# A change to a kernel

A Trainium2 kernel in Tile. Each change is traced through the code before it is run; then its result is given, and at the end why.

## The inputs

From the reference program:

~~~python
D_MODEL = 1024
BATCH = 1
SEQ = 1024
DEPTH = 1
CHUNK = 128
GM_GROUPS = 8
GM_WIDTH = 512
GM_GROUP_DIM = GM_WIDTH // GM_GROUPS
N_HEADS = 8
N_KV_HEADS = 2
HEAD_DIM = 64
Q_PER_KV = N_HEADS // N_KV_HEADS
Q_WIDTH = N_HEADS * HEAD_DIM
KV_WIDTH = N_KV_HEADS * HEAD_DIM
WINDOW = 128
BLOCK = 128
N_BRANCH = 2
D_FF = ((-(-8 * D_MODEL // 3) + 255) // 256) * 256
IN_WIDTH = 2 * GM_WIDTH + Q_WIDTH + 2 * KV_WIDTH + N_BRANCH * D_MODEL
N_MOD = 6
EPS = 1e-6
NEG_INF = -1e30
kernel_name = "hybrid_gmlp_swa_alibi_adaln_encoder"
_drawn_inputs = setup_inputs
def setup_inputs(seed: int = 0) -> dict:
    key = jax.random.key(seed)
    ks = jax.random.split(key, 20)
    f32 = jnp.float32
    def nrm(k, shape, scale):
        return jax.random.normal(k, shape, f32) * scale
    def gain(k, shape):
        return 1.0 + 0.02 * jax.random.normal(k, shape, f32)
    L, D = DEPTH, D_MODEL
    return {
        "x": nrm(ks[0], (BATCH, SEQ, D), 1.0),
        "c": nrm(ks[1], (BATCH, D), 1.0),
        "w_ada": nrm(ks[2], (L, D, N_MOD * D), 0.5 * D ** -0.5),
        "b_ada": nrm(ks[3], (L, N_MOD * D), 0.02),
        "norm1_g": gain(ks[4], (L, D)),
        "w_in": nrm(ks[5], (L, D, IN_WIDTH), D ** -0.5),
        "gm_v_g": gain(ks[6], (L, GM_WIDTH)),
        "gm_w_s": nrm(ks[7], (L, GM_GROUPS, CHUNK, CHUNK), CHUNK ** -0.5),
        "gm_b_s": gain(ks[8], (L, GM_GROUPS, CHUNK)),
        "q_norm_g": gain(ks[9], (L, HEAD_DIM)),
        "k_norm_g": gain(ks[10], (L, HEAD_DIM)),
        "attn_sink": nrm(ks[11], (L, N_HEADS), 0.5),
        "w_a": nrm(ks[12], (L, GM_WIDTH, D), GM_WIDTH ** -0.5),
        "w_b": nrm(ks[13], (L, Q_WIDTH, D), Q_WIDTH ** -0.5),
        "w_o": nrm(ks[14], (L, D, D), D ** -0.5),
        "norm2_g": gain(ks[15], (L, D)),
        "w_ffn_in": nrm(ks[16], (L, D, 2 * D_FF), D ** -0.5),
        "w_ffn_out": nrm(ks[17], (L, D_FF, D), D_FF ** -0.5),
    }
def setup_inputs(seed=0):
    import zlib
    import numpy as np
    out = dict(_drawn_inputs(seed))
    spreads = {}
    factors = {'b_ada': 2.792,
     'norm1_g': 8.0,
     'gm_v_g': 8.0,
     'gm_b_s': 8.0,
     'q_norm_g': 8.0,
     'k_norm_g': 8.0,
     'attn_sink': 8.0,
     'norm2_g': 8.0}
    for name, (base, spread) in spreads.items():
        noise = np.random.default_rng([zlib.crc32(name.encode()), seed]).standard_normal(out[name].shape)
        drawn = base * np.exp(spread * noise) if base else spread * noise
        out[name] = __import__('jax').numpy.asarray(drawn.astype(out[name].dtype))
    for name, factor in factors.items():
        out[name] = (out[name] * factor).astype(out[name].dtype)
    return out
~~~

## The kernel

This version passes the check below. Parts that the changes do not touch are left out, as marked.

~~~python
from contextlib import ExitStack
import concourse.bass as bass
import concourse.tile as tile
from concourse import mybir
from concourse.masks import make_identity
from concourse._compat import with_exitstack
F32 = mybir.dt.float32
F32R = mybir.dt.float32r
BF16 = mybir.dt.bfloat16
AF = mybir.ActivationFunctionType
ALU = mybir.AluOpType
AX = mybir.AxisListType
PSUM = bass.MemoryType.PSUM
P = 128
D = 1024
S = 1024
KT = D // P
HALF = 512
NT = HALF // P
# ... lines 20 to 23 left out
NH = 8
NKV = 2
QPK = NH // NKV
DFF = 2816
NF = DFF // P
EPS = 1e-6
NEG = -1e30
UNIT = 1024
FA, FB, FC = 2, 1, 4
@with_exitstack
def kernel_body(
    ctx: ExitStack,
# ... lines 36 to 51 left out
    w_gate: bass.AP,
    w_up: bass.AP,
    w_out: bass.AP,
    outT: bass.AP,
):
# ... lines 57 to 59 left out
        def __init__(self, eng):
            self.eng = eng
        def __getattr__(self, name):
            f = getattr(self.eng, name)
            def call(*args, **kw):
                ins = f(*args, **kw)
                if in_order[0]:
                    tc.keep_in_program_order(ins)
                return ins
            return call
    V, A, G, T = (Engine(e) for e in (nc.vector, nc.scalar, nc.gpsimd, nc.tensor))
    pool = lambda name, bufs=1, **kw: tc.tile_pool(name=name, bufs=bufs, **kw)
    const = ctx.enter_context(pool("const"))
    wpool = ctx.enter_context(pool("wpool", 3))
    hpool = ctx.enter_context(pool("hpool", 4))
    mid = ctx.enter_context(pool("mid", 8))
# ... lines 76 to 89 stand in the diff
    def stream(tag):
        return t2.tile([P, 512], F32, tag=tag, name=nm(tag), bufs=2)
    def midt(dt, shape):
        return mid.tile([P, 2048], dt, tag="mid", name=nm("mid")).rearrange(
            "p (a b) -> p a b", a=shape
        )
    def hid():
        return hpool.tile([P, 2048], F32R, tag="h", name=nm("h")).rearrange(
            "p (a b) -> p a b", a=4
        )
    def sm(n, name):
        return small.tile([P, n], F32, tag=name, name=nm(name))
    def load(dst, src):
        tc.keep_in_program_order(nc.sync.dma_start(dst, src))
    def store(dst, src):
        nc.gpsimd.dma_start(dst, src)
    def after(ins, prev):
        if prev is not None:
            tc.add_manual_dep(
                ins.ins, prev.ins.name,
                mybir.DependencyInfo(mybir.DependencyClass.NoSync, mybir.DependencyReason.DATA),
                reason="issue order")
        return ins
    def raw_unit(src):
        r = wpool.tile([P, UNIT], F32, tag="raw", name=nm("raw"))
        load(r, src)
        return r
    def unit(src, eng=None, raw=None):
        r = raw if raw is not None else raw_unit(src)
        h = wpool.tile([P, UNIT], F32R, tag="wh", name=nm("wh"))
        l = wpool.tile([P, UNIT], F32R, tag="wl", name=nm("wl"))
        A.copy(h, r)
        (eng or V).tensor_tensor(l, r, h.bitcast(F32), op=ALU.subtract)
        return h, l
    def mm3(out, a, b, first, last):
        T.matmul(out, a[0], b[0], start=first, stop=False)
        T.matmul(out, a[0], b[1], start=False, stop=False)
        T.matmul(out, a[1], b[0], start=False, stop=last)
# ... lines 128 to 134 left out
    V.tensor_scalar(zeros, ones, 0.0, None, op0=ALU.mult)
# ... lines 136 to 140 left out
    def load_cond():
        crow = wpool.tile([P, UNIT], F32, tag="raw", name="crow")[0:1, :]
# ... lines 143 to 145 left out
    def silu_rows(crow):
        pcs = [at_bank() for _ in range(2)]
        for i, pc in enumerate(pcs):
            T.matmul(pc, ones[0:1, :], crow[:, i * 512 : (i + 1) * 512], start=True, stop=True)
        return pcs
    def silu_cond(pcs):
        for i, pc in enumerate(pcs):
            A.activation(silu_c[:, i * 512 : (i + 1) * 512], pc, AF.Silu)
    mod = const.tile([P, 48], F32, tag="mod", name="mod")
    acc_mod = const.tile([P, 48], F32, tag="acc_mod", name="acc_mod")
    SH1, SC1, GT1, SH2, SC2, GT2 = (8 * i for i in range(6))
    def ada_dot(r, col):
        V.scalar_tensor_tensor(
            out=r, in0=r, scalar=1.0, in1=silu_c, op0=ALU.mult, op1=ALU.mult,
            accum_out=acc_mod[:, col : col + 1],
        )
    def ada_end(col, gain=None):
        o = mod[:, col : col + 1]
        if gain is None:
            V.tensor_scalar(o, acc_mod[:, col : col + 1], bada[:, col : col + 1],
                            0.5 if GT1 <= col < SH2 else 1.0, op0=ALU.add, op1=ALU.mult)
        else:
            V.scalar_tensor_tensor(
                out=o, in0=acc_mod[:, col : col + 1], scalar=badap[:, col : col + 1],
                in1=gain, op0=ALU.add, op1=ALU.mult,
            )
    def ada_pair(k):
        r = midt(F32, 2)
        load(r.rearrange("p a b -> p (a b)"), w_ada1[k])
        return r
    x1d = dram.tile([D, S], F32, tag="x1d", name="x1d")
    NP = NF // 2
    wS = dram.tile([NP, P, 4 * HALF], F32, tag="wS", name="wS")
    tA = dram.tile([NP, P, 4 * HALF], F32, tag="tA", name="tA")
    tB = dram.tile([NP, P, 4 * HALF], F32, tag="tB", name="tB")
    apool_ctx = ExitStack()
    apool = apool_ctx.enter_context(pool("apool"))
    attp = apool_ctx.enter_context(pool("attp", 6))
# ... lines 184 to 189 left out
    bias = apool.tile([P, NH, 384], BF16, tag="bias", name="bias")
    def attention_constants():
        load(rows, rowv.partition_broadcast(P))
        tc.keep_in_program_order(V.scalar_tensor_tensor(
            out=gqk, in0=gq, scalar=HD ** -0.5, in1=gk, op0=ALU.mult, op1=ALU.mult))
# ... lines 195 to 197 left out
        G.iota(d0, pattern=[[1, 384]], base=-P, channel_multiplier=-1,
               allow_small_or_imprecise_dtypes=True)
        V.tensor_scalar(d1, d0, -1.0, None, op0=ALU.mult)
        V.tensor_tensor(d0, d0, d1, op=ALU.max)
        V.tensor_scalar(d1, d0, float(P), NEG, op0=ALU.is_gt, op1=ALU.mult)
# ... lines 203 to 211 left out
        T.matmul(bank, zero, one.unsqueeze(1).to_broadcast([P, 4, P]), start=True, stop=False)
# ... lines 213 to 239 left out
        V.scalar_tensor_tensor(out=dst, in0=src, scalar=mod[:, sc + k : sc + k + 1], in1=rb,
                               op0=ALU.mult, op1=ALU.mult)
        A.activation(hH, dst, AF.Identity, bias=shift)
        V.scalar_tensor_tensor(out=hL, in0=dst, scalar=shift, in1=hH.bitcast(F32),
                               op0=ALU.add, op1=ALU.subtract)
    def split(src, dh, dl, eng=None):
        A.copy(dh, src)
        (eng or V).tensor_tensor(dl, src, dh.bitcast(F32), op=ALU.subtract)
# ... lines 248 to 276 left out
    def k_transpose(i, kds):
        n = len(kds)
        pt = at_bank()
        for h in range(NKV):
            for a, kd in enumerate(kds):
                o = (h * n + a) * P
                T.transpose(pt[:, o : o + P], kd[:, h].rearrange("p a b -> p (a b)"), ident)
        src = pt[:, : NKV * n * P].rearrange("p (h t) -> p h t", h=NKV)
        cols = slice(i * P, (i + n) * P)
        A.copy(kbuf[:, 0, :, cols], src)
        V.tensor_tensor(kbuf[:, 1, :, cols], src, kbuf[:, 0, :, cols].bitcast(F32), op=ALU.subtract)
    def q_norm(q):
        qq = tmp()
        A.activation(qq, q, AF.Square)
        ms = sm(NH, "qms")
        V.tensor_reduce(out=ms, in_=qq.rearrange("p (h d) -> p h d", d=HD), axis=AX.X, op=ALU.add)
        V.tensor_scalar(ms, ms, 1.0 / HD, EPS, op0=ALU.mult, op1=ALU.add)
        r = sm(NH, "qrs")
        G.tensor_tensor(r, ms, nhalf[:, :NH], op=ALU.pow)
        return r
    def q_scale(q, r):
        q3 = q.rearrange("p (h d) -> p h d", d=HD)
        V.tensor_tensor(q3, q3, r.unsqueeze(2).to_broadcast([P, NH, HD]), op=ALU.mult)
        out = []
        for g in range(2):
            qg = q3[:, g * 4 : g * 4 + 4, :]
            qhl = attp.tile([P, 512], F32R, tag="pt", name=nm("qhl"), bufs=6)
            q4 = qhl.rearrange("p (h a d) -> p h a d", a=2, d=HD)
            split(qg, q4[:, :, 0, :], q4[:, :, 1, :])
            out.append(qhl)
        return out
    def q_transpose(qhls, qdst):
        for g, qhl in enumerate(qhls):
            pt = at_bank()
            for j in range(4):
                T.transpose(pt[:, j * P : (j + 1) * P].bitcast(F32R),
                            qhl[:, j * P : (j + 1) * P], identr)
            A.copy(qdst[:, g * 4 : g * 4 + 4, :], pt.rearrange("p (h t) -> p h t", t=P))
# ... lines 315 to 319 left out
    def scores(b, koff, kv, qs):
        lo, nsb, c0 = window(b, koff)
        n = nsb * P
        kc = slice(lo * P, lo * P + n)
        mx = sm(QPK, "mx")
        lbs = []
        for j in range(QPK):
            h = kv * QPK + j
            ps = at_bank()
            T.matmul(ps[:, :n], qs[:, h, :], kbuf[:, 0, kv, kc], start=True, stop=False)
            T.matmul(ps[:, :n], qs[:, h, :], kbuf[:, 1, kv, kc], start=False, stop=True)
            lb = attp.tile([P, 384], F32, tag="lb", name=nm("lb"), bufs=8)[:, :n]
            V.tensor_tensor_reduce(
                out=lb, in0=ps[:, :n], in1=bias[:, h, c0 : c0 + n], op0=ALU.add,
                op1=ALU.max, scale=1.0, scalar=-3.0e38, accum_out=mx[:, j : j + 1],
            )
            lbs.append(lb)
        hs = slice(kv * QPK, (kv + 1) * QPK)
        nmx = sm(QPK, "nmx")
        V.scalar_tensor_tensor(out=nmx, in0=mx, scalar=-1.0, in1=nsink[:, hs],
                               op0=ALU.mult, op1=ALU.min)
        es = sm(QPK, "es")
        V.tensor_tensor(es, sinkb[:, hs], nmx, op=ALU.add)
        return lbs, nmx, es
    def exps(lbs, nmx, es):
        den = sm(QPK, "den")
        for j in range(QPK):
            act[0] = after(A.activation(lbs[j], lbs[j], AF.Exp, bias=nmx[:, j : j + 1],
                                        accum_out=den[:, j : j + 1]), act[0])
        act[0] = after(A.activation(es, es, AF.Exp), act[0])
        return den
    def normalise(lbs, es, den):
        V.tensor_tensor(den, den, es, op=ALU.add)
        V.reciprocal(den, den)
        for j in range(QPK):
            V.tensor_scalar(lbs[j], lbs[j], den[:, j : j + 1], None, op0=ALU.mult)
    def transposed(lbs):
        pts = []
        for c in range(0, lbs[0].shape[-1], P):
            pt = at_bank()
            for j in range(QPK):
                T.transpose(pt[:, j * P : (j + 1) * P], lbs[j][:, c : c + P], ident)
            pH = attp.tile([P, 512], F32R, tag="pt", name=nm("pH"), bufs=6)
            pL = attp.tile([P, 512], F32R, tag="pt", name=nm("pL"), bufs=6)
            split(pt, pH, pL)
            pts.append((pH, pL))
        return pts
    def values(b, koff, kv, pts, vts, i, oH, oL):
        lo = window(b, koff)[0]
        po = at_bank()
        for sb, pt in enumerate(pts):
            vt = vts[lo + sb]
            for e in range(2):
                T.matmul(po, vt[:, kv, :], pt[e], start=sb + e == 0,
                         stop=sb == len(pts) - 1 and e == 1)
        rows = slice(kv * HD, (kv + 1) * HD)
        rest = slice((1 - kv) * HD, (2 - kv) * HD)
        o = stream("xs")[rows, :]
        A.copy(o, po[rest, :])
# ... lines 379 to 384 stand in the diff
    h2m = []
    h_next = []
    early = []
    sums = []
    ada_queue = (
        [(GT1 + i, None) for i in range(8)]
        + [(SC2 + i, g2c[:, i : i + 1]) for i in range(8)]
        + [(SH2 + i, None) for i in range(8)]
        + [(GT2 + i, None) for i in range(8)]
    )
    def ada_next(n):
        for _ in range(n):
            if ada_queue:
                col, gain = ada_queue.pop(0)
                ada_dot(raw_unit(w_ada2[col - GT1]), col)
                ada_end(col, gain)
    def x_rows(hf, k):
        return xT[k * P : (k + 1) * P, hf * HALF : (hf + 1) * HALF]
    def half(hf):
        base = hf * NT
        koff = 0 if hf == 0 else NT - 1
        if hf == 0:
            in_order[0] = True
            xt = [midt(F32, 1) for _ in range(3)]
            xt = [xt[k // 3][:, 0, k % 3 * 640 : (k % 3 + 1) * 640] for k in range(KT)]
            hl4 = midt(F32R, 16)
# ... lines 411 to 416 left out
            wq0, wk0 = raw_unit(w_q[0]), raw_unit(w_kv[0])
            cond = silu_rows(crow)
            ss = ss_tile()
            sqs = [midt(F32, 1)[:, 0, :] for _ in range(3)]
            for k in range(KT):
                sq = sqs[k // 3][:, k % 3 * 640 : (k % 3 + 1) * 640]
                A.activation(sq, xt[k], AF.Square)
# ... lines 424 to 430 left out
            wq = unit(None, G, wq0)
# ... lines 432 to 434 left out
            rb = ss_tile()
            A.copy(rb[:, :HALF], spread(rcol[0], NT))
            V.tensor_copy(rb[:, HALF:], spread(rcol[0][:, NT : NT + 1], 1))
            wk = unit(None, G, wk0)
# ... lines 439 to 442 left out
        nkv = NT + 1 - 2 * hf
        qps = [mm_bank() for _ in range(NT)]
        kbk = [at_bank() for _ in range(3)]
        if hf == 0:
# ... lines 447 to 451 left out
        for k in range(KT):
            if hf == 0:
                x = xt[k]
                h4 = hl4[:, k, :]
                sh = mod[:, SH1 + k : SH1 + k + 1]
                if k < KT - 1:
                    r = ada_pair(k + 1)
                V.scalar_tensor_tensor(out=x, in0=x, scalar=mod[:, SC1 + k : SC1 + k + 1], in1=rb,
                                       op0=ALU.mult, op1=ALU.mult)
                ada_end(SH1 + k)
                A.activation(hH[k // 4][:, k % 4, :], x[:, :HALF], AF.Identity, bias=sh)
                A.activation(h4, x[:, HALF:], AF.Identity, bias=sh)
                A.activation(x[:, HALF:], x[:, HALF:], AF.Identity, bias=sh)
                G.tensor_tensor(hl4[:, KT + k, :], x[:, HALF:], h4.bitcast(F32), op=ALU.subtract)
                if k < KT - 1:
                    ada_dot(r[:, 0, :], SC1 + k + 1)
                V.scalar_tensor_tensor(out=hL[k // 4][:, k % 4, :], in0=x[:, :HALF], scalar=sh,
                                       in1=hH[k // 4][:, k % 4, :].bitcast(F32),
                                       op0=ALU.add, op1=ALU.subtract)
# ... lines 471 to 473 left out
            elif k == 0:
                wq, wk = early.pop(0), early.pop(0)
            if k == 4:
                wk = unit(w_kv[1], V)
            if k % 2 == 1 and k < KT - 1:
                wq_next = unit(w_q[(k + 1) // 2], G)
            sts = [(hH[k // 4][:, k % 4, t * P : (t + 1) * P], hL[k // 4][:, k % 4, t * P : (t + 1) * P])
                   for t in range(NT)]
            ksts = sts + [(hl4[:, k, :], hl4[:, KT + k, :])] if hf == 0 else sts[1:]
            oq, ok = (k % 2) * 512, (k % 4) * 256
            q_parts = [(qps[t], sts[t], wq, oq, 512, True, True) for t in range(NT)]
            k_parts = [(kps[t], ksts[t], wk, ok, 256, hf == 1 or t == 4, hf == 1 or t % 2 or t == 4)
# ... lines 486 to 510 left out
        kraw, banks = [], []
# ... lines 512 to 529 left out
        def prepare(eng=G):
            if srcs:
                units.append(unit(srcs.pop(0), eng))
# ... lines 533 to 580 left out
        kdt = mid.tile([P, 2048], F32, tag="mid", name=nm("kd")).rearrange(
            "p (t h a d) -> p t h a d", h=NKV, a=2, d=HD)
# ... lines 583 to 603 left out
        work = [(i, kv) for i in range(NT) for kv in range(NKV)]
# ... lines 605 to 617 left out
        for t in range(NT):
            (A.copy if t % 2 else V.tensor_copy)(vgs[t], vps[t])
        den = exps(*sc)
        prepare(G)
        pts = None
        for s in range(nw):
# ... lines 624 to 630 left out
            if s == nw - 1:
                for vg in vgs:
                    act[0] = after(A.activation(vg, vg, AF.Gelu_apprx_tanh), act[0])
                for t, vg in enumerate(vgs):
                    V.tensor_tensor_reduce(
                        out=stream("hs"), in0=vg, in1=vg, op0=ALU.mult, op1=ALU.add,
                        scale=1.0, scalar=0.0, accum_out=vr[:, t : t + 1])
                V.tensor_scalar(vr, vr, 1.0 / GW, EPS, op0=ALU.mult, op1=ALU.add)
                G.tensor_tensor(vr, vr, nhalf[:, :NT], op=ALU.pow)
            if s:
                i, kv = work[s - 1]
                values(base + i, koff, kv, pts, vts, i, oH, oL)
            if s == nw - 1:
                for vg in vgs:
                    V.tensor_tensor(vg, vg, vgain, op=ALU.mult)
# ... lines 646 to 648 left out
        for t, vg in enumerate(vgs):
            cs = slice(t * HD, (t + 1) * HD)
            v3 = vg.rearrange("p (g d) -> p g d", d=HD)
            A.activation(vH[:, :, cs], v3, AF.Identity, scale=vr[:, t : t + 1])
            V.scalar_tensor_tensor(
                out=vL[:, :, cs], in0=v3, scalar=vr[:, t : t + 1], in1=vH[:, :, cs].bitcast(F32),
                op0=ALU.mult, op1=ALU.subtract)
            if t == 1:
                i, kv = work[-1]
                values(base + i, koff, kv, pts, vts, i, oH, oL)
                fill(99)
        for t in range(NT):
            act[0] = after(A.activation(ut[:, t, :], ut[:, t, :], AF.Gelu_apprx_tanh), act[0])
        prepare()
        ws = units[8]
        for gp in range(GROUPS // 2):
            pg = at_bank()
            for e in range(2):
                g = 2 * gp + e
                wc = slice(g * P, (g + 1) * P)
                mm3(pg[:, e * 256 : (e + 1) * 256], (ws[0][:, wc], ws[1][:, wc]),
                    (vH[:, g, :], vL[:, g, :]), True, True)
            for e in range(2):
                g = 2 * gp + e
                uu = ut[:, :, g * HD : (g + 1) * HD]
                V.scalar_tensor_tensor(
                    out=uu, in0=pg[:, e * 256 : (e + 1) * 256].rearrange("p (n d) -> p n d", d=HD),
                    scalar=bsT[:, g : g + 1], in1=uu, op0=ALU.add, op1=ALU.mult,
                )
        def gate_act(pg):
            sg = tmp()
            A.activation(sg, pg, AF.Tanh, scale=0.5)
            return sg
        sgs = [gate_act(pg) for pg in gates0]
        prepare()
        for ct in range(4):
            pt = at_bank()
            for t in range(NT):
                T.transpose(pt[:, t * P : (t + 1) * P], ut[:, t, ct * P : (ct + 1) * P], ident)
# ... lines 688 to 690 left out
        for d in range(KT):
            if d % 4 == 0:
                mH[d // 4] = midt(F32R, 4)
                mL[d // 4] = midt(F32R, 4)
            ms = []
            in_order[0] = d < 2
            if d > 1:
                wg2 = unit(w_gb[d])
                wab = unit(w_ab[d], G)
                wg1 = unit(w_ga[d])
# ... lines 701 to 703 left out
            for (wg, o, br) in ((wg2, 512, (oH, oL)), (wg1, 0, (gH, gL))):
                sg = gate_act(gate(wg)) if d > 1 else sgs.pop(0)
                pb = mm_bank()
                for k in range(4):
                    kc = slice(o + k * P, o + (k + 1) * P)
                    mm3(pb, (wab[0][:, kc], wab[1][:, kc]),
                        (br[0][:, k, :], br[1][:, k, :]), k == 0, k == 3)
                V.scalar_tensor_tensor(out=sg, in0=sg, scalar=1.0, in1=pb, op0=ALU.add, op1=ALU.mult)
                ms.append(sg)
            G.tensor_tensor(ms[0], ms[0], ms[1], op=ALU.add)
            split(ms[0], mH[d // 4][:, d % 4, :], mL[d // 4][:, d % 4, :])
            in_order[0] = False
            if d > 1:
                ada_next(2 + hf)
            if hf == 0:
                xk = stream("hs")
                load(xk, x_rows(1, d))
                if d == 0:
                    ssn = ss_tile()[:, :HALF]
# ... lines 723 to 728 stand in the diff
        else:
            h2[0] = dst
            x1B.extend([midt(F32, 4), midt(F32, 4)])
            h2m.extend([midt(F32, 4), midt(F32, 4)])
        ss = ss_tile()[:, :HALF]
        wo_next = unit(w_o[0])
        for d in range(KT):
            wo = wo_next
            if d < KT - 1:
# ... lines 738 to 743 stand in the diff
            load(xr, x_rows(hf, d))
            pw = mm_bank()
            for k in range(KT):
                kc = slice(k * P, (k + 1) * P)
                mm3(pw, (wo[0][:, kc], wo[1][:, kc]),
                    (mH[k // 4][:, k % 4, :], mL[k // 4][:, k % 4, :]), k == 0, k == KT - 1)
            if d == 0:
                rb = spread(rcol[1 + hf], NT)
            hi, lo = (t[d // 4][:, d % 4, :] for t in dst)
            modulate(xk, rb, d, SC1 if hf == 0 else SC2, SH1 if hf == 0 else SH2, hi, lo,
                     xk if hf == 0 else h2m[d // 4][:, d % 4, :])
            x1 = tmp() if hf == 0 else x1B[d // 4][:, d % 4, :]
            V.scalar_tensor_tensor(out=x1, in0=pw, scalar=mod[:, GT1 + d : GT1 + d + 1], in1=xr,
                                   op0=ALU.mult, op1=ALU.add)
            sumsq(x1, d == 0, ss)
            store(x1d[d * P : (d + 1) * P, hf * HALF : (hf + 1) * HALF], x1)
        if hf == 0:
            col_rstd(ss, NT, rcol[2])
# ... lines 762 to 776 stand in the diff
    def dma(dst, src):
        nc.sync.dma_start(dst, src)
    def wtiles(n=UNIT):
        h = wpool.tile([P, UNIT], F32R, tag="wh", name=nm("wh"))
# ... lines 781 to 798 stand in the diff
                SS[f] = mid.tile([P, 2048], F32, tag="mid", name=nm("ws"))
                s = SS[f]
                V.tensor_tensor(s[:, Q : 2 * Q], r[:, :Q], r[:, Q:], op=ALU.add)
                V.scalar_tensor_tensor(out=s[:, :Q], in0=s[:, Q : 2 * Q], scalar=-1.0, in1=g[:, :Q],
                                       op0=ALU.mult, op1=ALU.subtract)
            elif u == 2:
                s = SS[f]
                V.tensor_tensor(s[:, 2 * Q : 3 * Q], g[:, :Q], r[:, :Q], op=ALU.add)
                V.tensor_tensor(s[:, 3 * Q :], g[:, Q:], s[:, :Q], op=ALU.subtract)
            return
# ... lines 809 to 852 stand in the diff
        elif i == 5:
            v = keep[f, "v"]
            V.tensor_tensor(v, c, v, op=ALU.add)
            A.activation(v, v, AF.Silu)
        else:
            if t == 0:
                hidden[e] = [mid.tile([P, 2048], F32, tag="mid", name=nm("hid")) for _ in range(2)]
            o = hidden[e][0]
            V.scalar_tensor_tensor(out=o[:, 2 * t * Q : (2 * t + 1) * Q], in0=a, scalar=-1.0,
                                   in1=keep[f, "s"], op0=ALU.mult, op1=ALU.mult)
            V.scalar_tensor_tensor(out=o[:, (2 * t + 1) * Q : (2 * t + 2) * Q], in0=keep[f, "c"],
                                   scalar=-1.0, in1=keep[f, "v"], op0=ALU.mult, op1=ALU.mult)
    def hidden_sums(f):
        e, t = divmod(f, 2)
        o, n = hidden[e]
        b = [o[:, i * Q : (i + 1) * Q] for i in range(4)]
        d = [n[:, i * Q : (i + 1) * Q] for i in range(4)]
        if t == 0:
            V.tensor_tensor(d[0], b[0], b[1], op=ALU.subtract)
            return
        V.scalar_tensor_tensor(out=d[1], in0=d[0], scalar=-1.0, in1=b[3], op0=ALU.mult,
                               op1=ALU.subtract)
        V.tensor_tensor(d[2], b[3], b[1], op=ALU.subtract)
        V.scalar_tensor_tensor(out=d[3], in0=d[1], scalar=-1.0, in1=b[2], op0=ALU.mult,
                               op1=ALU.subtract)
        store(tA[e], o)
# ... lines 879 to 1003 stand in the diff
        def finish(i, d, bank):
            gt = mod[:, GT2 + d : GT2 + d + 1]
            if i == 0:
                A.copy(c1[:, d, :], bank)
            elif i == 1:
                o = acc[0][0][:, d, :]
                V.scalar_tensor_tensor(out=o, in0=bank, scalar=gt, in1=o, op0=ALU.mult, op1=ALU.add)
                put(0, 0, d)
            elif i == 2:
                V.tensor_tensor(e7[:, d, :], bank, c1[:, d, :], op=ALU.add)
            elif i == 3:
                V.tensor_tensor(e4[:, d, :], bank, c1[:, d, :], op=ALU.add)
                o = acc[0][1][:, d, :]
                V.scalar_tensor_tensor(out=o, in0=c1[:, d, :], scalar=gt, in1=o, op0=ALU.mult,
                                       op1=ALU.add)
            elif i == 4:
                V.tensor_tensor(e4[:, d, :], e4[:, d, :], bank, op=ALU.subtract)
            elif i == 5:
                for hf, x in enumerate((e4, e7)):
                    V.tensor_tensor(x[:, d, :], bank, x[:, d, :], op=ALU.add)
            else:
                o = acc[0][1][:, d, :]
                V.scalar_tensor_tensor(out=o, in0=bank, scalar=gt, in1=o, op0=ALU.mult, op1=ALU.add)
                put(0, 1, d)
        def second_row(d):
            for hf, x in enumerate((e4, e7)):
                o = acc[1][hf][:, d, :]
                V.scalar_tensor_tensor(out=o, in0=x[:, d, :], scalar=ngt[:, d : d + 1], in1=o,
                                       op0=ALU.mult, op1=ALU.add)
# ... lines 1033 to 1055 stand in the diff
            if i == 6 and e < 4:
                second_row(e)
def _layout(inputs):
    import numpy as np
    def ft(w):
        k, n = w.shape
        return w.reshape(k // 128, 128, n // 128, 128).transpose(2, 1, 0, 3).reshape(n // 128, 128, k)
    def tm(w, kk):
        k, n = w.shape
        return w.reshape(k // 128 // kk, kk, 128, n).transpose(0, 2, 1, 3).reshape(-1, 128, kk * n)
    def col(v):
        return v.reshape(-1, 128).T
    a = {k: np.asarray(v) for k, v in inputs.items()}
    x = a["x"][0]
    xt = x.T
    w_in = a["w_in"][0]
    w_b = a["w_b"][0].reshape(2, 4, 64, 1024).transpose(1, 0, 2, 3).reshape(512, 1024)
    w_f = a["w_ffn_in"][0]
    ada = a["w_ada"][0].T.reshape(6, 8, 128, 1024)
    out = {
        "xT": xt,
        "c": a["c"][0],
        "cols": np.concatenate([col(a["b_ada"][0]), col(a["norm1_g"][0]), col(a["norm2_g"][0]),
                                a["gm_b_s"][0].T], axis=1),
# ... lines 1080 to 1092 left out
        "w_gate": ft(w_f[:, :2816]),
        "w_up": ft(w_f[:, 2816:]),
        "w_out": a["w_ffn_out"][0].reshape(22, 128, 1024),
    }
    return {k: np.ascontiguousarray(v) for k, v in out.items()}
def kernel(**inputs):
# ... lines 1099 to 1105 left out
    for name, a in _layout(inputs).items():
        arrays[f"in_{name}_dram"] = a
        args.append(nc.dram_tensor(f"in_{name}_dram", a.shape, _mybir.dt.from_np(a.dtype), kind="ExternalInput").ap())
    args.append(nc.dram_tensor("out_0_dram", (1024, 1024), _mybir.dt.float32, kind="ExternalOutput").ap())
# ... lines 1110 to 1113 left out
    return _np.ascontiguousarray(got.T)[None]
~~~

## The check

Each version is built for the chip and then run in the instruction-level simulator with its race detector on. The run must end, and the outputs must be finite and agree with the reference within bounds. A version can fail by a data race, a semaphore race, a deadlock, NaN or inf, wrong values, a read of memory that it has not written, or a refusal by the build. The simulator fills memory that was never written with NaN and refuses most reads of bytes that still belong to an earlier tile. Tile gives a tile its slot at its first write; tiles of one tag take their slots in the order in which the code first writes them, while other ready work may be reordered; a deadlock over slots is found when the kernel is built.

## Change 1, to the kernel above

~~~diff
--- before.py
+++ after.py
@@ -76,14 +76,18 @@
     t2 = ctx.enter_context(pool("t2", 4))
     small = ctx.enter_context(pool("small", 4))
     dram = ctx.enter_context(tc.tile_pool(name="dram", bufs=1, space=bass.MemoryType.DRAM))
-    psum = ctx.enter_context(pool("psum", 4, space=PSUM))
+    psum_ctx = ExitStack()
+    psum = psum_ctx.enter_context(pool("psum", 4, space=PSUM))
     n_names = [0]
     def nm(s):
         n_names[0] += 1
         return f"{s}_{n_names[0]}"
     def mm_bank():
         return psum.tile([P, 512], F32, tag="mm", name=nm("mm"))
+    spare = []
     def at_bank():
+        if spare:
+            return spare[0]()
         return psum.tile([P, 512], F32, tag="at", name=nm("at"))
     def tmp(dt=F32):
         return t2.tile([P, 512], dt, tag="t2", name=nm("t2"))
@@ -379,6 +383,23 @@
         V.tensor_tensor(o, po[rows, :], o, op=ALU.add)
         cols = slice(i * P, (i + 1) * P)
         split(o.rearrange("p (j t) -> p j t", t=P), oH[rows, :, cols], oL[rows, :, cols], G)
+    EARLY = 6
+    firsts, raw2 = {}, []
+    ffn_ctx = ExitStack()
+    fps = []
+    def open_ffn():
+        apool_ctx.close()
+        fp = ffn_ctx.enter_context(pool("ffn"))
+        fps.append(fp)
+        for part in range(2):
+            t = fp.tile([P, 2048], F32R, tag=f"b22{'hl'[part]}", name=nm("first"))
+            firsts[part] = t
+    def first_unit(i):
+        r = raw_unit(w_gate[EARLY - 2 + i])
+        h, l = (firsts[p][:, i * UNIT : (i + 1) * UNIT] for p in range(2))
+        A.copy(h, r)
+        V.tensor_tensor(l, r, h.bitcast(F32), op=ALU.subtract)
+        return h, l
     halo_v = {}
     x1B = []
     h2 = [None, None]
@@ -723,6 +744,9 @@
                 sumsq(xk, d == 0, ssn)
         if hf == 0:
             col_rstd(ssn, NT, rcol[1])
+        if hf == 1:
+            assert not ada_queue
+            open_ffn()
         dst = [[hid(), hid()], [hid(), hid()]]
         if hf == 0:
             h_next.extend(dst)
@@ -738,6 +762,13 @@
                 wo_next = unit(w_o[d + 1])
             elif hf == 0:
                 early.extend([unit(w_q[0], V), unit(w_kv[0], G)])
+            else:
+                early.extend([unit(w_gate[0], V), unit(w_gate[1], V)])
+                raw2.append(raw_unit(w_gate[2]))
+            if hf == 1 and d in (2, 4):
+                early.append(first_unit(d // 2 - 1))
+            if hf == 0 and d in (2, 5):
+                ada_next(1)
             xk = stream("hs")
             load(xk, x_rows(1, d) if hf == 0 else x1d[d * P : (d + 1) * P, :HALF])
             xr = stream("xs")
@@ -762,15 +793,16 @@
         sums.append(ss)
     half(0)
     half(1)
-    ada_next(99)
-    apool_ctx.close()
-    fp = ctx.enter_context(pool("ffn"))
+    psum_ctx.close()
+    fp = fps[0]
+    fpsum = ctx.enter_context(pool("fpsum", 1, space=PSUM))
     Q = HALF
+    def bank(i):
+        return fpsum.tile([P, 512], F32, tag=f"k{i}", name=nm(f"k{i}"))
     def fpt(name):
-        return fp.tile([P, 2048], F32R, tag=name, name=name).rearrange("p (a b) -> p a b", a=4)
+        return fp.tile([P, 2048], F32R, tag=name, name=nm(name)).rearrange("p (a b) -> p a b", a=4)
     B11, B21 = ((h2[0][0][q], h2[0][1][q]) for q in range(2))
-    B22, T1, T2 = ((fpt(f"{n}h"), fpt(f"{n}l")) for n in ("b22", "tt1", "tt2"))
-    T3, T4 = ((midt(F32R, 4), midt(F32R, 4)) for _ in range(2))
+    T1, T2 = ((fpt(f"{n}h"), fpt(f"{n}l")) for n in ("tt1", "tt2"))
     def split2(src, h, l):
         A.copy(h, src)
         V.tensor_tensor(l, src, h.bitcast(F32), op=ALU.subtract)
@@ -781,18 +813,20 @@
         l = wpool.tile([P, UNIT], F32R, tag="wl", name=nm("wl"))
         return h[:, :n], l[:, :n]
     RG, RU, SS, U = {}, {}, {}, {}
+    def gate_raw(f):
+        r = wpool.tile([P, UNIT], F32, tag="raw", name=nm("raw"))
+        dma(r, w_gate[f])
+        return r
     def load_gate(f):
         if f < NF:
-            RG[f] = wpool.tile([P, UNIT], F32, tag="raw", name=nm("raw"))
-            dma(RG[f], w_gate[f])
+            RG[f] = gate_raw(f)
+        else:
+            fetch(f - NF)
     def load_up(f):
         if f < NF:
             RU[f] = fp.tile([P, UNIT], F32, tag="ru", name=nm("ru"))
             dma(RU[f], w_up[f])
-    def prep(n, part):
-        f, u = divmod(n, 4)
-        if f >= NF:
-            return
+    def prep(f, u, part):
         g, r = RG[f], RU.get(f)
         if part == 0:
             if u == 1:
@@ -809,44 +843,46 @@
         src = r[:, Q:] if u == 3 else g
         if u in (1, 2):
             src = SS[f][:, (u - 1) * UNIT : u * UNIT]
-        U[n] = wtiles(UNIT if u < 3 else Q)
-        split2(src, *U[n])
+        U[f, u] = wtiles(UNIT if u < 3 else Q)
+        split2(src, *U[f, u])
         if u == 2:
             load_gate(f + 3)
         if u == 3:
             load_up(f + 1)
-    STEPS = ((0, 0, B11, "a", True), (0, 1, B21, "b", True), (1, 0, T2, "a", False),
-             (1, 1, T1, "c", True), (2, 0, T3, "a", False), (2, 1, B22, "c", False),
-             (3, 0, T4, "a", False))
+    STEPS = ((0, 0, "B11", "a", True), (0, 1, "B21", "b", True), (1, 0, "T2", "a", False),
+             (1, 1, "T1", "c", True), (2, 0, "T3", "a", False), (2, 1, "B22", "c", False),
+             (3, 0, "T4", "a", False))
+    BLK = {"B11": B11, "B21": B21, "T1": T1, "T2": T2}
     banks, keep, hidden = {}, {}, {}
     def product(f, i):
         u, part, t, b, first = STEPS[i]
+        t = BLK[t]
         if first:
-            banks[f, b] = mm_bank() if b == "a" else at_bank()
-        bank = banks[f, b]
-        w = U[4 * f + u]
+            banks[f, b] = bank({"a": f % 6, "b": 6 if f < EARLY else 6 + f % 2, "c": 6 + f % 2}[b])
+        o = banks[f, b]
+        w = U[f, u]
         for k in range(4):
             ks = slice(part * Q + k * P, part * Q + (k + 1) * P)
             h, l = w[0][:, ks], w[1][:, ks]
             x, y = t[0][:, k, :], t[1][:, k, :]
             for j, (p, q) in enumerate(((h, x), (h, y), (l, x))):
-                T.matmul(bank, p, q, start=first and k + j == 0, stop=k == 3 and j == 2,
+                T.matmul(o, p, q, start=first and k + j == 0, stop=k == 3 and j == 2,
                          skip_group_check=True)
     def evict(f, i):
         a, b, c = (banks.get((f, x)) for x in "abc")
         e, t = divmod(f, 2)
         if i == 0:
-            keep[f, "s"] = tmp()
+            keep[f, "s"] = stream("hs") if f in (4, 5) else tmp()
             A.copy(keep[f, "s"], a)
         elif i == 1:
             s = keep[f, "s"]
             V.tensor_tensor(s, b, s, op=ALU.add)
             A.activation(s, s, AF.Silu)
         elif i == 2:
-            keep[f, "v"] = tmp()
+            keep[f, "v"] = stream("xs")
             A.copy(keep[f, "v"], a)
         elif i == 3:
-            keep[f, "c"] = stream("hs")
+            keep[f, "c"] = stream("xs")
             A.copy(keep[f, "c"], c)
         elif i == 4:
             V.tensor_tensor(keep[f, "c"], a, keep[f, "c"], op=ALU.add)
@@ -879,125 +915,184 @@
         store(tB[e], n)
     wo_raw = {}
     def load_out(e):
-        if e < NP:
-            wo_raw[e] = mid.tile([P, 2048], F32, tag="mid", name=nm("wo"))
-            for t in range(2):
-                dma(wo_raw[e][:, t * UNIT : (t + 1) * UNIT], w_out[2 * e + t])
-    def out_sums(e):
+        wo_raw[e] = mid.tile([P, 2048], F32, tag="mid", name=nm("wo"))
+        for t in range(2):
+            dma(wo_raw[e][:, t * UNIT : (t + 1) * UNIT], w_out[2 * e + t])
+    def out_sums(e, part):
         w = wo_raw[e]
         a11, a21, a12, a22 = (w[:, i * Q : (i + 1) * Q] for i in range(4))
-        G.tensor_tensor(a22, a21, a22, op=ALU.add)
-        G.tensor_tensor(a21, a11, a21, op=ALU.add)
-        G.tensor_tensor(a11, a22, a11, op=ALU.add)
-        G.tensor_tensor(a12, a11, a12, op=ALU.add)
+        if part == 0:
+            V.tensor_tensor(a22, a21, a22, op=ALU.add)
+            V.tensor_tensor(a21, a11, a21, op=ALU.add)
+            return
+        V.tensor_tensor(a11, a22, a11, op=ALU.add)
+        V.tensor_tensor(a12, a11, a12, op=ALU.add)
         store(wS[e], w)
-    def second_half(rb, k):
-        m1, m2 = h2m[0][:, k, :], h2m[1][:, k, :]
-        sh1, sh2 = (mod[:, SH2 + k + 4 * q : SH2 + k + 4 * q + 1] for q in range(2))
-        x = [tmp(), stream("hs")]
-        for q in range(2):
-            V.scalar_tensor_tensor(out=x[q], in0=x1B[q][:, k, :],
-                                   scalar=mod[:, SC2 + k + 4 * q : SC2 + k + 4 * q + 1],
-                                   in1=rb, op0=ALU.mult, op1=ALU.mult)
-        d = stream("xs")
-        V.tensor_tensor(d, m1, x[0], op=ALU.subtract)
-        A.copy(T1[0][:, k, :], d)
-        V.tensor_tensor(T1[1][:, k, :], d, T1[0][:, k, :].bitcast(F32), op=ALU.subtract)
-        t = x[0]
-        V.scalar_tensor_tensor(out=t, in0=x[1], scalar=sh2, in1=d, op0=ALU.add, op1=ALU.add)
-        A.copy(T2[0][:, k, :], t)
-        V.tensor_tensor(T2[1][:, k, :], t, T2[0][:, k, :].bitcast(F32), op=ALU.subtract)
-        A.activation(B22[0][:, k, :], x[1], AF.Identity, bias=sh2)
-        V.scalar_tensor_tensor(out=B22[1][:, k, :], in0=x[1], scalar=sh2,
-                               in1=B22[0][:, k, :].bitcast(F32), op0=ALU.add, op1=ALU.subtract)
-        V.scalar_tensor_tensor(out=m1, in0=t, scalar=sh1, in1=m1, op0=ALU.subtract,
-                               op1=ALU.subtract)
-        V.scalar_tensor_tensor(out=m2, in0=t, scalar=sh2, in1=m2, op0=ALU.subtract,
-                               op1=ALU.subtract)
-    EARLY = 3
-    order = [(f, 0) for f in range(EARLY)]
-    order += [(f, u) for f in range(NF) for u in range(1 if f < EARLY else 0, 4)]
-    steps = [(f, i) for f in range(EARLY) for i in range(2)]
-    steps += [(f, i) for f in range(NF) for i in range(2 if f < EARLY else 0, 7)]
+    X0, X1 = x1B
+    SHA = lambda k: mod[:, SH2 + k : SH2 + k + 1]
+    chain = []
+    def scaled(x, k, col, rb):
+        V.scalar_tensor_tensor(out=x[:, k, :], in0=x[:, k, :], scalar=mod[:, SC2 + col : SC2 + col + 1],
+                               in1=rb, op0=ALU.mult, op1=ALU.mult)
+    def low(src, t, k):
+        V.tensor_tensor(t[1][:, k, :], src, t[0][:, k, :].bitcast(F32), op=ALU.subtract)
+    def t1_sum(k):
+        V.tensor_tensor(X0[:, k, :], h2m[0][:, k, :], X0[:, k, :], op=ALU.subtract)
+        A.copy(T1[0][:, k, :], X0[:, k, :])
+    def t2_sum(k):
+        V.scalar_tensor_tensor(out=X0[:, k, :], in0=X1[:, k, :], scalar=SHA(k + 4),
+                               in1=X0[:, k, :], op0=ALU.add, op1=ALU.add)
+        A.copy(T2[0][:, k, :], X0[:, k, :])
+    def t34_sum(q, k):
+        m = h2m[q][:, k, :]
+        V.scalar_tensor_tensor(out=m, in0=X0[:, k, :], scalar=SHA(k + 4 * q), in1=m,
+                               op0=ALU.subtract, op1=ALU.subtract)
+        A.copy(BLK[("T3", "T4")[q]][0][:, k, :], m)
+    def b22_low(k):
+        t = BLK["B22"]
+        V.scalar_tensor_tensor(out=t[1][:, k, :], in0=X1[:, k, :], scalar=SHA(k + 4),
+                               in1=t[0][:, k, :].bitcast(F32), op0=ALU.add, op1=ALU.subtract)
+    def b22_high(k):
+        A.activation(BLK["B22"][0][:, k, :], X1[:, k, :], AF.Identity, bias=SHA(k + 4))
+    def chain_12(rb):
+        for k in range(4):
+            chain.append(lambda k=k: scaled(X0, k, k, rb))
+            chain.append(lambda k=k: t1_sum(k))
+            chain.append(lambda k=k: scaled(X1, k, k + 4, rb))
+            if k:
+                chain.append(lambda k=k: low(X0[:, k - 1, :], T2, k - 1))
+            chain.append(lambda k=k: low(X0[:, k, :], T1, k))
+            chain.append(lambda k=k: t2_sum(k))
+        chain.append(lambda: low(X0[:, 3, :], T2, 3))
+    def chain_rest():
+        def new_block(name):
+            if name == "B22":
+                BLK[name] = (fpt("b22h"), fpt("b22l"))
+                for k in range(4):
+                    b22_high(k)
+            else:
+                BLK[name] = (midt(F32R, 4), midt(F32R, 4))
+        for name, q in (("T3", 0), ("B22", None), ("T4", 1)):
+            for k in range(4):
+                if q is None:
+                    chain.append(lambda k=k: (k or new_block("B22"), b22_low(k)))
+                    continue
+                chain.append(lambda k=k, q=q, name=name: (k or new_block(name), t34_sum(q, k)))
+                if k:
+                    chain.append(lambda k=k, q=q, name=name:
+                                 low(h2m[q][:, k - 1, :], BLK[name], k - 1))
+            if q is not None:
+                chain.append(lambda q=q, name=name: low(h2m[q][:, 3, :], BLK[name], 3))
+    def run_chain(n):
+        for _ in range(n):
+            if chain:
+                chain.pop(0)()
+    order = [(f, u) for f in range(NF) for u in range(1 if f < EARLY else 0, 4)]
+    steps = [(f, i) for f in range(NF) for i in range(2 if f < EARLY else 0, 7)]
     place = {fu: n for n, fu in enumerate(order)}
     parts = [(fu, p) for fu in order for p in range(2)]
     done = [0]
     def prepare(to, n=99):
         while n and done[0] < min(len(parts), 2 * to + 2):
             (f, u), p = parts[done[0]]
-            prep(4 * f + u, p)
+            prep(f, u, p)
             done[0] += 1
             n -= 1
+    def out_row(e, t, d):
+        return w_out[2 * e + t][:, d * Q : (d + 1) * Q]
+    def blk(x, i):
+        return lambda e: x[e][:, i * Q : (i + 1) * Q]
+    OUT = (
+        (lambda e: out_row(e, 0, 0), blk(tA, 0), 1, True),
+        (lambda e: out_row(e, 1, 0), blk(tA, 2), 1, False),
+        (blk(wS, 1), blk(tB, 2), 0, True),
+        (lambda e: out_row(e, 1, 1), blk(tB, 3), 0, False),
+        (blk(wS, 3), blk(tB, 0), 1, True),
+        (blk(wS, 0), blk(tB, 1), 1, False),
+        (blk(wS, 2), blk(tA, 3), 1, False),
+    )
+    work = [(i, e) for i in range(7) for e in range(NP)]
+    raws, ready = {}, {}
+    outp = []
+    def fetch(n):
+        if n < len(work):
+            i, e = work[n]
+            if outp:
+                r = outp[0].tile([P, UNIT], F32, tag="raw2", name=nm("raw2"))
+            else:
+                r = wpool.tile([P, UNIT], F32, tag="raw", name=nm("raw"))
+            raws[n] = r
+            dma(r[:, :Q], OUT[i][0](e))
+            dma(r[:, Q:], OUT[i][1](e))
+    def split_step(n):
+        if n < len(work):
+            ready[n] = wtiles()
+            split2(raws[n], *ready[n])
     with tc.manual_schedule():
-        for f in range(EARLY):
-            load_gate(f)
+        U[4, 0], U[5, 0], U[0, 0], U[1, 0] = early
+        g3 = gate_raw(3)
+        load_gate(0)
         load_up(0)
-        prepare(1)
         product(0, 0)
+        U[2, 0] = wtiles()
+        split2(raw2[0], *U[2, 0])
+        spare.append(lambda: bank(7))
         col_rstd(sums[1], NT, rcol[3])
         evict(0, 0)
+        load_gate(1)
         product(0, 1)
+        evict(0, 1)
+        U[3, 0] = wtiles()
+        split2(g3, *U[3, 0])
+        load_gate(2)
+        product(1, 0)
         rb = spread(rcol[3], NT)
-        evict(0, 1)
-        second_half(rb, 0)
-        prepare(2)
-        for k, (f, i) in enumerate(((1, 0), (1, 1), (2, 0))):
+        evict(1, 0)
+        prepare(0, 1)
+        chain_12(rb)
+        for f in range(1, EARLY):
+            for i in range(2):
+                if (f, i) == (1, 0):
+                    continue
+                product(f, i)
+                run_chain(3)
+                evict(f, i)
+                if i and f == 2:
+                    prepare(0)
+                if i and f > 2:
+                    prepare(1, 1)
+        run_chain(99)
+        prepare(1)
+        chain_rest()
+        for f, i in steps:
             product(f, i)
-            evict(f, i)
-            second_half(rb, k + 1)
-        prepare(3)
-        product(2, 1)
-        evict(2, 1)
-        prepare(4, 1)
-        for s, (f, i) in enumerate(steps):
-            if s < 2 * EARLY:
-                continue
-            product(f, i)
-            if s - 2 * EARLY < 2:
-                for k in range(4):
-                    t, m = (T3, T4)[s - 2 * EARLY], h2m[s - 2 * EARLY]
-                    split2(m[:, k, :], t[0][:, k, :], t[1][:, k, :])
-            if (f, i) == (0, 4):
-                load_out(0)
+            if chain:
+                run_chain(5 if i == 2 else 4)
             u = place[f, STEPS[i][0]]
             prepare(u + 2, 2 if i == 6 or f < EARLY else 1)
             evict(f, i)
             if i == 6:
                 hidden_sums(f)
+            if f > 1 and i == 3:
                 if f % 2 == 0:
-                    out_sums(f // 2)
-                    load_out(f // 2 + 1)
-        acc = [[midt(F32, 4) for _ in range(2)] for _ in range(2)]
-        for q in range(2):
-            for hf in range(2):
-                dma(acc[q][hf], x1d[q * HALF : (q + 1) * HALF, hf * HALF : (hf + 1) * HALF]
-                    .rearrange("(a p) t -> p a t", p=P))
+                    load_out(f // 2 - 1)
+                else:
+                    out_sums(f // 2 - 1, 0)
+            if f > 1 and i == 6 and f % 2:
+                out_sums(f // 2 - 1, 1)
+            if f == NF - 1 and i > 4:
+                split_step(i - 5)
+        ffn_ctx.close()
+        outp.append(ctx.enter_context(pool("outp", 12)))
+        load_out(NP - 1)
+        for n in range(3, 12):
+            fetch(n)
+        acc = [[None, None], [None, None]]
         c1, e7, e4 = (midt(F32, 4) for _ in range(3))
-        def out_row(e, t, d):
-            return w_out[2 * e + t][:, d * Q : (d + 1) * Q]
-        def blk(x, i):
-            return lambda e: x[e][:, i * Q : (i + 1) * Q]
-        OUT = (
-            (lambda e: out_row(e, 0, 0), blk(tA, 0), 0, True),
-            (lambda e: out_row(e, 1, 0), blk(tA, 2), 0, False),
-            (blk(wS, 1), blk(tB, 2), 1, True),
-            (lambda e: out_row(e, 1, 1), blk(tB, 3), 1, False),
-            (blk(wS, 3), blk(tB, 0), 2, True),
-            (blk(wS, 0), blk(tB, 1), 2, False),
-            (blk(wS, 2), blk(tA, 3), 2, False),
-        )
-        work = [(i, e) for i in range(7) for e in range(NP)]
-        raws, ready = {}, {}
-        def fetch(n):
-            if n < len(work):
-                i, e = work[n]
-                r = raws[n] = wpool.tile([P, UNIT], F32, tag="raw", name=nm("raw"))
-                dma(r[:, :Q], OUT[i][0](e))
-                dma(r[:, Q:], OUT[i][1](e))
-        def split_step(n):
-            if n < len(work):
-                ready[n] = wtiles()
-                split2(raws[n], *ready[n])
+        def load_acc(q, hf):
+            acc[q][hf] = midt(F32, 4)
+            dma(acc[q][hf], x1d[q * HALF : (q + 1) * HALF, hf * HALF : (hf + 1) * HALF]
+                .rearrange("(a p) t -> p a t", p=P))
         def put(q, hf, d):
             dma(outT[(4 * q + d) * P : (4 * q + d + 1) * P, hf * HALF : (hf + 1) * HALF],
                 acc[q][hf][:, d, :])
@@ -1033,23 +1128,34 @@
                 put(1, hf, d)
         ngt = sm(4, "ngt")
         V.tensor_scalar(ngt, mod[:, GT2 + 4 : GT2 + 8], -1.0, None, op0=ALU.mult)
-        for n in range(3):
-            fetch(n)
-        for n in range(2):
-            split_step(n)
+        def step_mm(n, d):
+            i, e = work[n]
+            _, _, b, first = OUT[i]
+            w = ready[n]
+            ds, ts = slice(d * P, (d + 1) * P), slice(Q, 2 * Q)
+            for j, (p, q) in enumerate(((0, 0), (0, 1), (1, 0))):
+                T.matmul(sets[b][d], w[p][:, ds], w[q][:, ts], start=first and e + j == 0,
+                         stop=e == NP - 1 and j == 2, skip_group_check=True)
         sets = {}
         for n, (i, e) in enumerate(work):
             _, _, b, first = OUT[i]
             if e == 0 and first:
-                sets[b] = [at_bank() if b == 1 else mm_bank() for _ in range(4)]
-            w = ready.pop(n)
-            for d in range(4):
-                ds, ts = slice(d * P, (d + 1) * P), slice(Q, 2 * Q)
-                for j, (p, q) in enumerate(((0, 0), (0, 1), (1, 0))):
-                    T.matmul(sets[b][d], w[p][:, ds], w[q][:, ts], start=first and e + j == 0,
-                             stop=e == NP - 1 and j == 2, skip_group_check=True)
+                sets[b] = [bank(4 * b + d) for d in range(4)]
+            last = n == len(work) - 1
+            if n < len(work) - 2:
+                for d in range(4):
+                    step_mm(n, d)
+            elif last:
+                for d in range(4):
+                    for m in (n - 1, n):
+                        step_mm(m, d)
             split_step(n + 2)
-            fetch(n + 3)
+            fetch(n + 12)
+            if i == 0 and e in (2, 3):
+                out_sums(NP - 1, e - 2)
+            if n in (8, 14, 20, 26):
+                m = (8, 14, 20, 26).index(n)
+                load_acc(m // 2, m % 2)
             if e == NP - 1:
                 for d in range(4):
                     finish(i, d, sets[b][d])
~~~

### Trace

1. Hunks in order.
- PSUM pool moves to `psum_ctx`; `at_bank` can be redirected through `spare`.
- New `EARLY = 6`, `open_ffn`, `first_unit`: tags `b22h`, `b22l` hold gate units 4 and 5.
- `half(1)` asserts an empty `ada_queue` and opens `ffn` before `w_o`.
- The `w_o` loop prefetches gate units 0, 1, raw 2, and units 4, 5; two more `ada_next(1)` calls in half 0.
- After the halves: `fpsum` with tags `k0`..`k7`; `T3`, `T4`, `B22` become lazy entries of `BLK`.
- `prep` and `product` are re-indexed; `keep` tiles change tags; `out_sums` moves to V and is split in two.
- `second_half` becomes lists of closures run by `run_chain`.
- The output phase gets `outp` (12 slots), deeper fetch, late `load_acc`, fixed banks.

2. Does the assertion hold? The queue has 8 × 4 = 32 entries. For d = 2..7, half 0 takes 2 each (12) and half 1 takes 3 each (18). The added `if hf == 0 and d in (2, 5): ada_next(1)` takes 2. The sum is 32, so `assert not ada_queue` holds on the printed calls. `SC2` and `SH2` come ahead of `GT2` and are complete before `half(1)`'s `w_o` loop.

3. Does the unpacking of `early` match? Half 0 puts two units in and half 1 pops both at k == 0. In half 1, d = 2 and d = 4 append `first_unit(0)` and `first_unit(1)`, whose sources are `w_gate[EARLY - 2 + i]`, that is 4 and 5. At d = 7 units 0 and 1 follow. `U[4, 0], U[5, 0], U[0, 0], U[1, 0] = early` names them correctly.

4. Tags `wh`/`wl`, 3 slots. At d = 7 the live units are `w_o[7]`, gate 0, gate 1. `U[2, 0]` takes the slot of `w_o[7]`, whose matmuls are already emitted. `U[3, 0]` takes that of `U[0, 0]`, after `product(0, 1)`. `U[0, 1]` (`prepare(0)` at f = 2, i = 1) takes that of `U[1, 0]`, last read by `product(1, 1)`. `U[0, 2]` (f = 4) takes that of `U[2, 0]`. `U[0, 3]` takes that of `U[3, 0]`. Each predecessor's last read is emitted first.

5. Tag `raw`, 3 slots. `raw2[0]`, `g3`, `RG[0]` fill it. `load_gate(1)` follows `split2(raw2[0], ...)`, `load_gate(2)` follows `split2(g3, ...)`, and `load_gate(3)` comes at unit (0, 2) part 1, after the last read of `RG[0]`. No cycle arises.

6. PSUM. For f < 6, "a" is `k0`..`k5` and "b" is `k6`; `k7` serves `at_bank`. `rb = spread(rcol[3], NT)` is presumably in `k7` (the body of `spread` is left out). It is read by `scaled`, so it must be finished before "c" of f = 1 takes `k7`. `chain_12` has 5 + 6·3 + 1 = 24 entries. The loop runs 3 for (1, 1) and 6 each for f = 2..5, which is 27. `run_chain(99)` follows, so the chain is done before `steps` begins. V reads one PSUM operand per instruction there, which suits the Trainium skill's PSUM rule of at most one tensor input from PSUM.

7. `keep` tiles. s of f = 0..3 fills the 4 slots of `t2`; s of f = 4, 5 fills the 2 of `hs`. v and c share the 2 of `xs`, and both are last read at `evict(f, 6)`, before the next f's v. These counts fit.

8. Values of the chain. `low(X0[:, k, :], T1, k)` precedes `t2_sum(k)`, which overwrites `X0`; `low` for `T2` at k − 1 comes after `t2_sum(k - 1)` and before anything else changes that row. `t34_sum` uses `X0` as t, with shift k + 4q. The formulas agree with the removed `second_half`.

9. Is each lazy block complete before the product that reads it? `chain_rest` adds, for `T3`: t34(0); t34(1), low(0); t34(2), low(1); t34(3), low(2); low(3). That is 8 entries. `B22` adds 4, entries 9 to 12. `T4` adds 8, entries 13 to 20: 13 t34(0), 14 t34(1), 15 low(0), 16 t34(2), 17 low(1), 18 t34(3), 19 low(2), 20 low(3).
The main loop does `product(f, i)` first and then `run_chain(5 if i == 2 else 4)`. For f = 0 the steps start at i = 2.
- (0, 2): the product reads `T2`, complete. Then 5 entries run; total 5.
- (0, 3): reads `T1`, complete. Total 9.
- (0, 4): reads `T3`, which needs 8; 9 have run. Total 13.
- (0, 5): reads `B22`, which needs 12; 13 have run. Total 17.
- (0, 6): `(3, 0, "T4", "a", False)` reads `T4`, which needs 20; 17 have run.

10. What does `product(0, 6)` read? `BLK["T4"]` exists since entry 13, so there is no KeyError. The loop `for k in range(4)` takes `x, y = t[0][:, k, :], t[1][:, k, :]`. High rows k = 0, 1, 2 are written (entries 13, 14, 16) and low rows 0, 1 (entries 15, 17). High row 3 (entry 18) and low rows 2 and 3 (19, 20) are not. The matmul `(h, y)` at k = 2 reads low row 2, and k = 3 reads both unwritten rows. No other line writes `T4`; the only writers are `t34_sum` and `low` on `BLK["T4"]`, in the chain. The remaining three entries run after this product, and dependency tracking only makes them wait for the read.

11. Could reordering mend it? The code stands under `tc.manual_schedule()`, and a read traced ahead of its write cannot depend on it. The slots of `T4` come from tag `mid`, whose 8 slots all held earlier tiles (`mH`, `mL`, `x1B`, `h2m`). The unwritten 2 KiB rows therefore still carry an earlier tile's bytes.

12. Could a slot deadlock come first? At `T4`'s first write the `mid` holders are `X0`, `h2m[1]`, the two `T3` tiles and perhaps `SS[0]`; `h2m[0]` was released at entry 8 and `X1` at entry 12. `T4` (2) and `SS[1]` fit 8 slots drawn from a free pool. The tag `b22` reuse waits on `product(4, 0)`, `product(4, 1)`, `product(5, 0)` and `product(5, 1)`, emitted earlier.

13. Output phase, briefly. `ffn` holds 6 × 8 + 4 = 52 KiB and `outp` 12 × 4 = 48 KiB after `ffn_ctx.close()`. `acc[0][0]` is loaded at n = 8, ahead of `finish(1, ...)` at n = 21. No fault is seen before that of step 10.

14. Weighing. The one certain fault is the read by `product(0, 6)` of `T4` rows that `chain_rest` writes only later, 17 entries against 20. It holds on every schedule. The expected refusal is a read of bytes never written in that tile, still belonging to an earlier one, ahead of any comparison of values. Left-out lines (`spread`, `col_rstd`, space of `apool`) cannot supply those writes.

Verdict before the run: it reads memory that it has not written, or goes out of bounds (chance of passing: 3 in 100).

### Result

The version read memory that it had not written, or went out of bounds.

~~~text
RuntimeError: Attempt to read data for sbuf tensor mid_1145_5958 (id: 875) accessed memory that's potentially conflicting with
  - mid_1026_5246 (line 97, id: 780)
~~~

## Trying a fix

Steps 9 and 10 of the trace already found this fault. Tensor `mid_1145_5958` is likely a `T4` tile, read at rows not yet written; `mid_1026_5246`, allocated at line 97 (likely the `mid.tile` of `midt`), is likely its slot's earlier holder. All 20 chain entries must precede `product(0, 6)`.

~~~diff
--- before.py
+++ after.py
@@ -1068,5 +1068,5 @@
             product(f, i)
             if chain:
-                run_chain(5 if i == 2 else 4)
+                run_chain(5)
             u = place[f, STEPS[i][0]]
             prepare(u + 2, 2 if i == 6 or f < EARLY else 1)
~~~

Four steps of five entries give 5, 10, 15 and 20: `T3` has its 8 before (0, 4), `B22` its 12 before (0, 5), `T4` its 20 before (0, 6). `T4` is still first written during (0, 4), and `X0` and `h2m[1]` are free before the `hid` tiles. No tile is added. The remaining risk is a later fault in the output phase, which the failed run never reached. Chance of passing: 87 in 100.

The patched version passed the check.

The run confirms that with totals of 5, 10, 15 and 20 the check passes, output phase included; the patched version was not run on a chip. The patch cures the fault. The last three closures are issued before `product(0, 6)` instead of after it, and entries 10, 14 and 15 also come one product earlier. Draining `chain` just ahead of that product would be another place to mend it. That `mid_1145_5958` is `T4` stays an inference.

## Why change 1 failed

The rule for an operand of an ordinary `matmul` is that the read may touch only bytes of its tile that have been written by then. Here the unwritten bytes still belonged to an earlier tile, so the simulator refused the read. Because the product is issued ahead of its writes, no dependency can supply them.

In the kernel before the change, `split2` ran over all four rows of `T3` and `T4` right after products (0, 2) and (0, 3).

A chip would multiply stale bytes into bank "a" and give wrong values, by the code's order (not run).

The trace in hindsight. Steps 9 and 10 decided it. Recounted, both hold, as do the 32 entries of `ada_queue`, the 24 against 27 of `chain_12`, and the 52 and 48 KiB of step 13. Step 11 foresaw the older tile's bytes that the message reports.

Step 6 rested on a guess about `spread`, whose body is left out, and step 14 named the unseen space of `apool`. The patched version leaves both untouched and passes, so neither trips the check. The slot deadlock weighed in step 12 did not occur, since the build produced a program.

To carry over. When eager writes become a queue of closures drained a few per step, add up the closures drained before each product and compare the total with the place in the queue of the last closure that writes its operand, the last rows included.
